# A change to a kernel

A Trainium2 kernel in raw Bass. Each change is traced through the code before it is run; then its result is given, and at the end why.

## The inputs

From the reference program:

~~~python
D_MODEL = 1024
BATCH = 1
SEQ = 256
DEPTH = 2
HEAD_DIM = 64
NA_HEADS = 8
DIFF_HEADS = 4
GQA_Q_HEADS = 8
GQA_KV_HEADS = 2
BRANCH_WIDTH = 512
N_BRANCHES = 3
D_FF = 2816
GRID_W = 64
NA_WIN_ROWS = 8
NA_WIN_COLS = 16
WINDOW = 128
BLOCK = 128
T5_BUCKETS = 32
T5_MAX_DIST = 128
T5_HEADS = DIFF_HEADS + GQA_Q_HEADS
NEG_INF = -1e30
EPS = 1e-6
PROJ_SPLITS = (
    NA_HEADS * HEAD_DIM, NA_HEADS * HEAD_DIM, NA_HEADS * HEAD_DIM,
    DIFF_HEADS * 2 * HEAD_DIM, DIFF_HEADS * 2 * HEAD_DIM, DIFF_HEADS * 2 * HEAD_DIM,
    GQA_Q_HEADS * HEAD_DIM, GQA_KV_HEADS * HEAD_DIM, GQA_KV_HEADS * HEAD_DIM,
)
W_IN_COLS = sum(PROJ_SPLITS)
PROJ_OFFSETS = tuple(sum(PROJ_SPLITS[:i + 1]) for i in range(len(PROJ_SPLITS) - 1))
CHUNK = 64
N_MEM = 256
N_A_LAYERS = DEPTH // 2
N_B_LAYERS = DEPTH - N_A_LAYERS
MAIN_WIDTH = 3 * D_MODEL // 4
MEM_WIDTH = D_MODEL // 4
MIX_WIDTH = MAIN_WIDTH + MEM_WIDTH
HG_HEAD_DIM = 128
HG_HEADS = MAIN_WIDTH // HG_HEAD_DIM
MEM_HEADS = 4
def setup_inputs(seed=0):
    out = dict(first_inputs(seed))
    for name, value in second_inputs(seed + 1).items():
        if name != "x":
            out[name + "_2"] = value
    return out
def setup_inputs(seed=0):
    import zlib
    import numpy as np
    out = dict(_drawn_inputs(seed))
    spreads = {}
    factors = {'b_gate': 8.0,
     'na_rpb': 3.627,
     'diff_subln_g': 3.693,
     'gqa_sink': 8.0,
     'ffn1_norm_2': 4.724,
     'mix_norm_2': 3.891,
     'mem_norm_2': 8.0,
     'mem_q_gain_2': 8.0,
     'mem_k_gain_2': 8.0,
     'hgrn_o_gain_2': 5.566,
     'fox_q_gain_2': 25.037,
     'kv_norm_2': 8.0,
     'fox_f_bias_2': 5.952,
     'fox_k_gain_2': 21.96,
     'ffn2_norm_2': 5.561}
    for name, (base, spread) in spreads.items():
        noise = np.random.default_rng([zlib.crc32(name.encode()), seed]).standard_normal(out[name].shape)
        drawn = base * np.exp(spread * noise) if base else spread * noise
        out[name] = __import__('jax').numpy.asarray(drawn.astype(out[name].dtype))
    for name, factor in factors.items():
        out[name] = (out[name] * factor).astype(out[name].dtype)
    return out
~~~

## The kernel

This version passes the check below. Parts that the changes do not touch are left out, as marked.

~~~python
import math
from contextlib import ExitStack
import numpy as np
import concourse.bass as bass
from concourse import mybir
F32 = mybir.dt.float32
F32R = mybir.dt.float32r
ALU = mybir.AluOpType
ACT = mybir.ActivationFunctionType
AX_X = mybir.AxisListType.X
P = 128
D_MODEL = 1024
SEQ = 256
DEPTH = 2
D_FF = 2816
KT = D_MODEL // P
FT = D_FF // P
TT = SEQ // P
HD = 64
# ... lines 20 to 27 left out
C_ID, C_BLK, C_PRE, C_ONE, C_NAM, C_SEG, C_LEFT, C_HM, C_CAUS, C_HOT, C_GM, C_END = np.cumsum(
    [0, P, P, P, P, GRID_W, 7 * P, P, 7 * HD, TT * SEQ, 512, 512]).tolist()
R_NORM, R_FINAL, R_FFN1, R_MIX, R_MEM, R_KV, R_FFN2 = 0, 48, 56, 72, 88, 104, 112
# ... lines 31 to 76 left out
        self.fill = [0] * 8
# ... lines 78 to 91 left out
def mixed_transformer(nc, A, C, out):
# ... lines 93 to 162 left out
    with ExitStack() as ctx:
        def sb(name, shape, dt=F32):
            return ctx.enter_context(nc.sbuf_tensor(name, shape, dt))
        def sem(name):
            return ctx.enter_context(nc.semaphore(name))
        ring_base = (nc.sbuf_base + 31) // 32 * 32
        sb("weights", [P, RING * SLOT + 8])
# ... lines 170 to 172 left out
        xT = sb("xT", [P, KT, SEQ])
# ... lines 174 to 177 left out
        accT = sb("accT", [P, 2, 2, SEQ])
        cst = sb("cst", [P, C_SEG])
        rows = sb("rows", [P, 2, P])
        cols = sb("cols", [P, 2, P])
        epsc = sb("epsc", [P, 1])
        memk = sb("memk", [P, DEPTH, 2, SEQ])
# ... lines 184 to 196 left out
        hll = nc.alloc_sbuf_tensor_at("hll", [P, 2, TT, P], F32R, offset=qn_base)
# ... lines 198 to 201 left out
        def at(name, off, shape, dt=F32):
            n = 4
            for s in shape[1:]:
                n *= s
            assert off + n <= ARENA - 32, (name, off + n)
            return nc.alloc_sbuf_tensor_at(name, shape, dt, offset=base + off)
        K = 1024
        natl = at("natl", 0, [P, 2, TT, D_MODEL])
        hot = at("hot", 16 * K, [P, 1024])
# ... lines 211 to 217 stand in the diff
        rstdm = at("rstdm", 74 * K, [P, SEQ])
        ssq = at("ssq", 81 * K, [P, 4])
        sqw = at("sqw", 56 * K, [P, 2, SEQ])
        rstdf = at("rstdf", 58 * K, [P, SEQ])
        onat = at("onat", 0, [P, TT, D_MODEL])
        act = at("act", 0, [P, FT, 2 * SEQ], F32R)
# ... lines 224 to 230 left out
        mrg = at("mrg", 59 * K, [P, KT, 2 * SEQ], F32R)
# ... lines 232 to 265 left out
        ps = ctx.enter_context(nc.psum_tensor("ps", [P, 8, 512], F32))
        ident, blk, pre, one = (cst[:, c:c + P] for c in (C_ID, C_BLK, C_PRE, C_ONE))
        gain = lambda tile, row: cols[:, tile, row:row + 1]
        raw_in = [sem(f"raw_in{i}") for i in range(RING)]
        hi_done, lo_done = sem("hi_done"), sem("lo_done")
        slot_done = sem("slot_done")
        acc_copied = sem("acc_copied")
        summed = sem("summed")
        acc_free = sem("acc_free")
        z_post = sem("z_post")
        gate_done = sem("gate_done")
        x_ready = sem("x_ready")
        sq_ready, sum_done, rstd_ready = sem("sq_ready"), sem("sum_done"), sem("rstd_ready")
        final_rstd = sem("final_rstd")
        h_hi, h_lo = sem("h_hi"), sem("h_lo")
# ... lines 281 to 284 left out
        filled = [sem(f"filled{i}") for i in range(8)]
        drained = [sem(f"drained{i}") for i in range(8)]
# ... lines 287 to 289 left out
        f_gate, lf_done = sem("f_gate"), sem("lf_done")
        hx_ready, hs_ready = sem("hx_ready"), sem("hs_ready")
        ho_sq, ho_rs, ho_n = sem("ho_sq"), sem("ho_rs"), sem("ho_n")
        hl_hi, seg_ready = sem("hl_hi"), sem("seg_ready")
        hs_half, hn_rs, hn_mul, hg_mul = sem("hs_half"), sem("hn_rs"), sem("hn_mul"), sem("hg_mul")
# ... lines 295 to 301 stand in the diff
        rows_turned, cols_in = sem("rows_turned"), sem("cols_in")
        ssq_done, diag_ready = sem("ssq_done"), sem("diag_ready")
        mk_sq, mk_rs = sem("mk_sq"), sem("mk_rs")
        small_exp = sem("small_exp")
        nat_turned, t5_done = sem("nat_turned"), sem("t5_done")
        lb_ready, fz_ready, fz_log, fl_ready = sem("lb_ready"), sem("fz_ready"), sem("fz_log"), sem("fl_ready")
        gate_out, gate_in = sem("gate_out"), sem("gate_in")
        o_ready, out_sem = sem("o_ready"), sem("out_sem")
        dve_link = sem("dve_link")
        block = ctx.enter_context(nc.Block())
        vecs = [(0, R_NORM, 0, A["norm_g"].rearrange("l j (k p) -> (l j k) p", p=P)),
# ... lines 313 to 319 stand in the diff
                (1, R_LB, 0, A["hgrn_lb_logits_2"].rearrange("l (k p) -> (l k) p", p=P)),
                (1, R_HG, 0, A["hgrn_o_gain_2"]),
                (1, R_SUB, 0, A["diff_subln_g"]),
                (1, R_FB, 116, A["fox_f_bias_2"].rearrange("(a n) -> a n", a=1))]
        for c in (0, HD):
            vecs += [(1, R_MQ, c, A["mem_q_gain_2"]), (1, R_MK, c, A["mem_k_gain_2"]), (1, R_FQ, c, A["fox_q_gain_2"]),
                     (1, R_FK, c, A["fox_k_gain_2"].rearrange("(a n) -> a n", a=1))]
        N_VEC = sum(v[0] for v in vecs) + 3
        def slot_sources(kind, arg, s):
            if kind == "start":
                return k_tiles(A["w_mem_kv_2"][s // 2])[:, :, SEQ * (s % 2):SEQ * (s % 2) + SEQ]
            if kind == "mix":
                w, s = (A["w_in"], s) if s < 15 else (A["w_gate"], s - 15)
# ... lines 333 to 344 left out
            if kind == "fox":
                c = SEQ * (6, 0, 1, 2, 3, 4, 5)[s]
                return k_tiles(A["w_in_b_2"][0])[:, :, c:c + SEQ]
# ... lines 348 to 354 left out
        @block.sync
        def _(sp):
            n = Place()
            def load(g, r, src):
                if not isinstance(g, int) or g >= RING:
# ... lines 360 to 367 stand in the diff
                if kind == "ffn":
                    w_gate, w_up, w_down = ffn_w[arg[0]]
                    def pair(i, j):
                        for m, w in enumerate((w_gate, w_up)):
                            load(n.g + 2 * i + m, (n.g + 2 * j + m) % RING, k_tiles(w)[:, :, bass.ds(i * SEQ, SEQ)])
                    ring_loop(sp, FT // 2, pair)
                    for s in range(FT // 2):
                        g = n.g + FT + s
                        load(g, g % RING, slot_sources("down", w_down, s))
# ... lines 377 to 385 stand in the diff
                sp.wait_ge(o_ready, 2 * t + 2)
                sp.dma_start(out[0].rearrange("(t p) d -> p t d", p=P)[:, t, :], onat[:, t, :]).then_inc(out_sem, 16)
            sp.wait_ge(out_sem, 16 * TT)
        @block.gpsimd
        def _(pool):
            n = Place()
            nc.gpsimd.memset(rows[:, :, :], 0.0).then_inc(zeroed, 1)
# ... lines 393 to 395 left out
            for tile, row, c, src in vecs:
                if tile == 1:
                    k, m = src.shape
                    pool.dma_start(rows[row:row + k, tile, c:c + m], src).then_inc(vec_in, 16)
            pool.dma_start(relb[:, :], A["rel_bias_table"]).then_inc(vec_in, 16)
            lam = A["diff_lambda"]
            pool.dma_start(lamp[:, :, :, :], bass.AP(lam.tensor, 0, [[0, P], [4 * HD, DEPTH], [HD, 4], [1, HD]])).then_inc(vec_in, 16)
            pool.dma_start(sinkc[:, :, :], bass.AP(A["gqa_sink"].tensor, 0, [[0, P], [8, DEPTH], [1, 8]])).then_inc(vec_in, 16)
            for l in range(DEPTH):
                pool.dma_start(rpbp[0:120, l, 48:79], A["na_rpb"][l].rearrange("h r c -> (h r) c")).then_inc(small_in, 16)
# ... lines 406 to 408 left out
            pool.dma_start(rpb_tab.rearrange("l r c -> r l c"), rpbp[0:120, :, :]).then_inc(tab_out, 16)
            pool.wait_ge(t5_done, 1)
            pool.dma_start(t5_tab, t5s[0:12, :]).then_inc(tab_out, 16)
            pool.wait_ge(tab_out, 32)
# ... lines 413 to 415 left out
            for kind, *arg in PLAN:
# ... lines 417 to 443 left out
                elif (kind, *arg[:1]) == ("ffn", 3):
                    pool.wait_ge(slot_done, n.g)
                    pool.dma_start(hcst[:, :], C[:, C_SEG:C_CAUS]).then_inc(hcst_in, 16)
                elif (kind, *arg[:1]) == ("ffn", 5):
                    pool.wait_ge(slot_done, n.g)
                    pool.dma_start(caus[:, :, :], C[:, C_CAUS:C_HOT].rearrange("p (a n) -> p a n", a=TT)).then_inc(hcst_in, 16)
                elif (kind, *arg[:1]) == ("ffn", 6):
# ... lines 451 to 453 left out
                    pool.dma_start(fb[:, 1], bass.AP(gate_tab.tensor, 0, [[0, P], [SEQ, 12], [1, SEQ]])).then_inc(gate_in, 16)
                n.g += SLOTS.get(kind, 0)
        @block.tensor
        def _(pe):
            n = Place()
            mm = nc.tensor.matmul
            def fill(b):
                if n.fill[b]:
                    pe.wait_ge(drained[b], n.fill[b])
                n.use(b)
            stats_due = []
            def statistics():
# ... lines 466 to 469 left out
                if what == "both":
                    mm(ps[:, 4, 0:SEQ], one, sqw[:, 0, :], start=True, stop=True)
                    mm(ps[:, 4, SEQ:], one, sq[:, 0, :], start=True, stop=True).then_inc(filled[4], 1)
# ... lines 473 to 478 left out
            def weights(g):
                pe.wait_ge(lo_done, g + 1)
            def acc_bank(e):
                if not isinstance(e, int) or e >= 2:
                    pe.wait_ge(summed, e - 1)
            def upper(dst, r, col, rhs, first):
                mm(dst, whi[:, r, col:col + P], rhs, start=first, stop=False, skip_group_check=True)
            def lower(dst, r, col, rhs, last):
                return mm(dst[:, 0:SEQ], wlo[:, r, col:col + P], rhs[:, 0:SEQ], start=False, stop=last, skip_group_check=True)
# ... lines 488 to 509 left out
            def token_slot(g, e, bank, src, hooks=None, waits=None):
                weights(g)
                acc_bank(e)
                for k in range(KT):
                    if waits:
                        waits(k)
                    w_hi, w_lo = (w[:, g % RING, k * SEQ:(k + 1) * SEQ] for w in (whi, wlo))
                    for t in range(TT):
                        dst = ps[:, bank, t * SEQ:(t + 1) * SEQ]
                        hi, lo = (src[:, k, b + t * P:b + (t + 1) * P] for b in (0, SEQ))
                        mm(dst, hi, w_hi, start=k == 0 and t == 0, stop=False, skip_group_check=True)
                        mm(dst, hi, w_lo, start=False, stop=False, skip_group_check=True)
                        last = mm(dst, lo, w_hi, start=False, stop=k == KT - 1, skip_group_check=True)
                    if hooks and k in hooks:
                        hooks[k]()
                last.then_inc(slot_done, 1)
# ... lines 526 to 533 left out
            def narrow_duo(g, rhs, waits, first):
# ... lines 535 to 541 left out
                for k in range(first, KT):
                    waits(k)
                    last = narrow((k,), g, 0, rhs)
                last.then_inc(slot_done, 1)
                narrow(range(4, KT), g + 1, 1, rhs).then_inc(slot_done, 1)
            def slot(g, gr, e, er, rhs, nts=(0, 1), hooks=None, waits=None):
                weights(g)
                acc_bank(e)
                for k in range(KT):
                    if waits:
                        waits(k)
                    last = part((k,), gr, er, rhs, nts)
                    if hooks and k in hooks:
                        hooks[k]()
                last.then_inc(slot_done, 1)
                if waits and stats_due:
                    statistics()
            def duo(g, e, rhs, waits, first, second=4, order=tuple(range(KT))):
# ... lines 560 to 562 left out
                for k in order[:first]:
                    waits(k)
# ... lines 565 to 570 left out
                for k in order[first:]:
                    waits(k)
                    last = part((k,), g, e, rhs, ends=ends)
                last.then_inc(slot_done, 1)
                part(order[second:], g + 1, e + 1, rhs, ends=ends).then_inc(slot_done, 1)
            def h_in(k):
                if k % 2 == 0:
                    pe.wait_ge(h_lo, 4 * (n.h - 1) + k // 2 + 1)
# ... lines 579 to 585 left out
            def qk_norm(src=qn, b=7):
# ... lines 587 to 589 left out
                mm(ps[:, b, :], blk, src[:, :, :].rearrange("p a n -> p (a n)"), start=True, stop=True).then_inc(filled[b], 1)
            def unit_steps(units, L, PT, queries, keys, values, ready):
# ... lines 592 to 621 left out
                def turn(u, c):
                    if 0 <= u < len(units) and not (c and units[u][0] == "diff"):
# ... lines 624 to 627 left out
                        for t in range(TT):
                            for a in range(TT):
                                last = nc.tensor.transpose(ps[:, b, t * SEQ + (1 - a) * P:t * SEQ + (2 - a) * P],
                                                           L[:, u % 2, c, a, t * P:(t + 1) * P], ident)
                        last.then_inc(filled[b], 1)
                        turned.setdefault(u, []).append((b, n.fill[b]))
                return mid, end, value_fill
            for kind, *arg in PLAN:
                if kind == "start":
                    def turn_in(i, j):
                        for k in (2 * j, 2 * j + 1):
                            for t in range(TT):
# ... lines 640 to 679 stand in the diff
                    n.h += 1
                elif kind == "ffn":
                    duo(n.g, n.e, h, h_in, 6)
                    if n.f == 0:
                        pe.wait_ge(mk_sq, 1)
                        for l, b in enumerate((7, 5)):
                            fill(b)
                            mm(ps[:, b, :], blk, qm[:, l].rearrange("p a n -> p (a n)"), start=True, stop=True).then_inc(filled[b], 1)
# ... lines 688 to 703 left out
                    for s in range(FT // 2):
                        weights(n.g + s)
                        r = (n.g + s) % RING
                        if s == 0:
                            for m in range(2):
                                pe.wait_ge(summed, n.e - 1 + m)
# ... lines 710 to 745 left out
                        last.then_inc(slot_done, 1)
# ... lines 747 to 749 left out
                elif kind == "mix":
                    e0 = n.e
                    def ready(k):
                        unit = MIX_UNITS[k][0]
                        pe.wait_ge(acc_free, e0 + {"na": 4, "diff": 10, "gqa": 15}[unit])
# ... lines 755 to 757 left out
                    for s in range(27):
                        step = MIX_STEPS.index(s) if s in MIX_STEPS else None
                        def between():
                            if s - 1 in V_SLOTS:
                                pe.wait_ge(acc_free, e0 + s)
# ... lines 763 to 804 left out
                elif kind == "out":
                    rhs, waits = (mrg, mrg, yh, yf)[arg[0]], h_in
                    if arg[0] == 2:
                        def waits(k):
# ... lines 809 to 858 left out
                elif kind == "hgrn":
                    e0 = n.e
                    turn_fill = {}
                    def head(what, hh, t):
# ... lines 863 to 910 left out
                        else:
                            root = hroot if hh == 1 else sq[:, 6:8, :]
# ... lines 913 to 931 left out
                    for s in range(2, 13):
                        if s == 2:
                            qk_norm()
                        hooks = {2 * p + 1: (lambda p=p: turn_at(s, p)) for p in range(3)}
# ... lines 936 to 956 left out
                elif kind == "fox":
                    q0 = n.q
# ... lines 959 to 1002 left out
                    for s in range(2, 7):
# ... lines 1004 to 1013 left out
                        hooks = {1: lambda: scores(i), 2: lambda: values(i - 2), 3: third,
                                 5: lambda: scores(i + 1), 6: lambda: values(i - 1)}
                        if s == 2:
                            hooks = {2: third, 3: lambda: qk_norm(sq[:, 6:8, :])}
# ... lines 1018 to 1032 left out
        def _(act_e):
            n = Place()
            fn = nc.scalar.activation
            guard = [None, None]
            def load_log():
                nc.scalar.preload_act_table_set("natural_log")
            def split(g, gr):
                if isinstance(g, int) and g >= TOTAL:
                    return
                act_e.wait_ge(raw_in[gr % RING], 4 * g + (16 - 4 * (gr % RING)))
                if not isinstance(g, int) or g >= RING:
                    act_e.wait_ge(slot_done, g - (RING - 1))
                fn(whi[:, gr % RING, :], raw[:, gr % RING, :], ACT.Copy).then_inc(hi_done, 1)
            stats_due = []
            def mean_log():
                n.use(4)
                act_e.wait_ge(filled[4], n.fill[4])
                if stats_due and stats_due[0] == "both":
                    fn(rstd[:, 0:SEQ], ps[:, 4, 0:SEQ], ACT.Ln, bias=gain(1, R_EPS), scale=1.0 / D_MODEL)
                    fn(rstdf[:, :], ps[:, 4, SEQ:], ACT.Ln, bias=epsc[:, 0:1], scale=1.0 / D_MODEL).then_inc(drained[4], 1)
                else:
                    m = SEQ + 2 if stats_due and stats_due[0] == "values" else SEQ
                    fn(rstd[:, 0:m], ps[:, 4, 0:m], ACT.Ln, bias=epsc[:, 0:1], scale=1.0 / D_MODEL).then_inc(drained[4], 1)
            def mean_root():
# ... lines 1057 to 1059 left out
                fn(rstd[:, 0:m], rstd[:, 0:m], ACT.Exp, scale=-0.5).then_inc(rstd_ready, 1)
                if what == "both":
                    fn(rstdf[:, :], rstdf[:, :], ACT.Exp, scale=-0.5).then_inc(final_rstd, 1)
            def norm_pair(j, row, x=None, src=xT, dst=h):
                act_e.wait_ge(x_ready, (n.x if x is None else x) + j + 1)
                for k in (2 * j, 2 * j + 1):
                    last = fn(dst[:, k, 0:SEQ], src[:, k, :], ACT.Copy, scale=gain(0, row + k))
                last.then_inc(h_hi, 1)
            def squares(j, x=None):
                act_e.wait_ge(x_ready, (n.x if x is None else x) + j + 1)
                fn(sq[:, 2 * j:2 * j + 2, :], xT[:, 2 * j:2 * j + 2, :], ACT.Square).then_inc(sq_ready, 1)
            def copy_out(g, c, e, er, only=None):
                if stats_due:
                    mean_log()
                if guard[c % 2]:
                    act_e.wait_ge(*guard[c % 2])
                act_e.wait_ge(slot_done, g + 1)
                b = 2 * (er % 2)
                if only is not None:
                    fn(accT[:, c % 2, only, :], ps[:, b + only, SEQ:], ACT.Copy).then_inc(acc_copied, 1)
                else:
                    fn(accT[:, c % 2, :, :], ps[:, b:b + 2, SEQ:], ACT.Copy).then_inc(acc_copied, 1)
                if stats_due:
                    mean_root()
            def token_out(g, bank, dst, scales):
                act_e.wait_ge(slot_done, g + 1)
                for t in range(TT):
                    last = fn(dst[:, t, :], ps[:, bank, t * SEQ:(t + 1) * SEQ], ACT.Copy, scale=scales[:, t:t + 1])
                last.then_inc(acc_copied, 1)
            def rsqrt(dst, srcs, width, drains, done):
                load_log()
                for b, (d, src) in zip(drains, srcs):
                    act_e.wait_ge(filled[b], n.fill[b])
                    fn(d, src, ACT.Ln, bias=epsc[:, 0:1], scale=1.0 / width).then_inc(drained[b], 1)
                for b in drains:
                    act_e.wait_ge(drained[b], n.fill[b])
                fn(dst, dst, ACT.Exp, scale=-0.5).then_inc(done, 1)
# ... lines 1097 to 1109 left out
            def rows_out(dst, src, b=6, scale=1.0):
                n.use(b)
                act_e.wait_ge(filled[b], n.fill[b])
                fn(dst, src, ACT.Copy, scale=scale).then_inc(drained[b], 1)
            def unit_steps(units, L, PT, y, ytile):
# ... lines 1115 to 1142 left out
                def end(k):
                    turned(k - 1, 0)
                    if 0 <= k - 2 < len(units):
                        u = k - 2
                        b = unit_banks(units[u][0], u)[2]
                        act_e.wait_ge(filled[b], n.use(b))
                        if units[u][0] == "diff":
                            fn(sq[:, u, :], ps[:, b, 0:SEQ], ACT.Copy).then_inc(drained[b], 1)
                        else:
# ... lines 1152 to 1157 stand in the diff
                    k, m = src.shape
# ... lines 1159 to 1192 stand in the diff
                    n.use(3)
                    n.use(5)
                    n.use(6)
                    split(5, 5)
                    token_out(3, 2, memv[:, 1], ssq)
                    guard[1] = (acc_free, 4)
                    fn(qm[:, 0], memk[:, 0], ACT.Square)
                    act_e.wait_ge(acc_free, 3)
                    fn(qm[:, 1], memk[:, 1], ACT.Square).then_inc(mk_sq, 1)
# ... lines 1202 to 1208 stand in the diff
                    stats_due.append(arg[0] if arg else "one")
                elif kind == "norm":
                    act_e.wait_ge(slot_done, n.g)
                    for j in range(4):
                        norm_pair(j, arg[0], n.x - 4)
                    n.h += 1
                elif kind == "normed":
                    n.h += 1
                elif kind == "ffn":
                    q0 = FT // 2 * n.f
                    for w in guard:
                        if w:
                            act_e.wait_ge(*w)
# ... lines 1222 to 1229 stand in the diff
                        fn(accT[:, c % 2], accT[:, c % 2], ACT.Silu).then_inc(silu_done, 1)
                        if not isinstance(i, int) or i or q0:
                            act_e.wait_ge(act_lo, q0 + i)
                        copy_out(g + 1, c + 1, e + 1, er + 1)
                        split(g + 2 + AHEAD, gr + 2 + AHEAD)
                        act_e.wait_ge(prod_ready, q0 + i + 1)
                        fn(act[:, bass.ds(2 * i, 2), 0:SEQ], accT[:, (c + 1) % 2], ACT.Copy).then_inc(act_hi, 1)
                        if not isinstance(i, int) or i < FT // 2 - 1:
                            copy_out(g + 2, c, e + 2, er)
                            split(g + 3 + AHEAD, gr + 3 + AHEAD)
# ... lines 1240 to 1245 stand in the diff
                        for l, b in enumerate((7, 5)):
                            n.use(b)
                            act_e.wait_ge(filled[b], n.fill[b])
                            fn(qm[:, l].rearrange("p a n -> p (a n)"), ps[:, b, :], ACT.Ln, bias=epsc[:, 0:1], scale=1.0 / HD)\
                                .then_inc(drained[b], 1)
                        for b in (7, 5):
                            act_e.wait_ge(drained[b], n.fill[b])
                        fn(qm[:, :], qm[:, :], ACT.Exp, scale=-0.5).then_inc(mk_rs, 1)
# ... lines 1254 to 1257 left out
                    if arg[0] == 6:
# ... lines 1259 to 1261 left out
                        fn(fz[:, 1, :], fz[:, 1, :], ACT.Exp, scale=-1.0).then_inc(fz_log, 1)
                        act_e.wait_ge(fz_log, 2)
                        load_log()
                        fn(fz[:, 1, :], fz[:, 1, :], ACT.Ln, bias=one[:, 0:1]).then_inc(fz_log, 1)
                        roots = ((sq[:, 6:8, :], 7), (qn, 5))
                        for d, b in roots:
                            act_e.wait_ge(filled[b], n.use(b))
                            fn(d[:, :, :].rearrange("p a n -> p (a n)"), ps[:, b, :], ACT.Ln, bias=epsc[:, 0:1],
                               scale=1.0 / HD).then_inc(drained[b], 1)
                        for d, b in roots:
                            act_e.wait_ge(drained[b], n.fill[b])
                            fn(d[:, :, :], d[:, :, :], ACT.Exp, scale=-0.5).then_inc(qn_rs, 1)
# ... lines 1274 to 1294 left out
                elif kind == "mix":
                    l = arg[0]
                    mid, end = unit_steps(MIX_UNITS, Lmix, PTmix, ymix, lambda k: k)
                    def gate(s):
                        if s >= 15:
                            t = accT[:, (n.c + s) % 2]
                            act_e.wait_ge(acc_free, n.e + s + 1)
# ... lines 1302 to 1307 left out
                    for s in range(27):
# ... lines 1309 to 1316 left out
                        if s in TOKEN_SLOTS:
                            v = TOKEN_SLOTS[s] * P
                            act_e.wait_ge(rstd_ready, n.n)
# ... lines 1320 to 1330 left out
                elif kind == "branch":
                    Lw = Lmix[:, 0].rearrange("p c a n -> p (c a n)")
                    for s in range(6):
# ... lines 1334 to 1340 left out
                        if s == 2:
                            act_e.wait_ge(ho_n, n.o)
                            fn(ymix[:, 4:8, 0:SEQ], sq[:, 4:8, :], ACT.Copy).then_inc(y_hi, 1)
# ... lines 1344 to 1375 left out
                elif kind == "hgrn":
                    def head(what, hh, t):
# ... lines 1378 to 1391 left out
                        elif what == "sums":
# ... lines 1393 to 1395 left out
                            root = hroot if hh // 2 == 1 else sq[:, 6:8, :]
# ... lines 1397 to 1400 left out
                        else:
                            root = hroot if hh == 1 else sq[:, 6:8, :]
# ... lines 1403 to 1421 left out
                    for s in range(13):
# ... lines 1423 to 1449 left out
                        if s == 1:
# ... lines 1451 to 1453 left out
                            fn(qn[:, :, :].rearrange("p a n -> p (a n)"), ps[:, b, :], ACT.Ln, bias=epsc[:, 0:1],
                               scale=1.0 / HD).then_inc(drained[b], 1)
# ... lines 1456 to 1491 left out
                elif kind == "fox":
# ... lines 1493 to 1533 left out
                    for s in range(7):
# ... lines 1535 to 1542 left out
                        elif s == 2:
                            load_log()
                            for d, b in ((qn, 3), (sq[:, 6:8, :], 7)):
                                act_e.wait_ge(filled[b], n.use(b))
                                fn(d[:, :, :].rearrange("p a n -> p (a n)"), ps[:, b, :], ACT.Ln, bias=epsc[:, 0:1],
                                   scale=1.0 / HD).then_inc(drained[b], 1)
# ... lines 1549 to 1580 left out
        def _(dve):
# ... lines 1582 to 1587 left out
            def split(g, gr):
                if isinstance(g, int) and g >= TOTAL:
                    return
                dve.wait_ge(hi_done, g + 1)
                v.tensor_tensor(wlo[:, gr % RING, :], raw[:, gr % RING, :], whi[:, gr % RING, :].bitcast(F32), ALU.subtract)\
                    .then_inc(lo_done, 1)
            def acc(er):
                return ps[:, 2 * (er % 2):2 * (er % 2) + 2, 0:SEQ]
            def add_up(dst, c, e, er, cr=None, scaled=True, root=None):
                dve.wait_ge(acc_copied, c + 1)
                v.tensor_tensor(dst, acc(er), accT[:, (c if cr is None else cr) % 2], ALU.add).then_inc(summed, 1)
                dve.wait_ge(summed, e + 1)
                if not scaled:
                    return
                if root is None:
                    dve.wait_ge(rstd_ready, n.n)
                v.tensor_tensor(dst, dst, rstd2 if root is None else root, ALU.mult).then_inc(acc_free, 1)
            def token_taken(c, e):
                dve.wait_ge(acc_copied, c + 1)
                dve.wait_ge(summed, e)
                v.memset(tick[:, 0:1], 0.0).then_inc(summed, 1)
                dve.wait_ge(acc_free, e)
                v.memset(tick[:, 1:2], 0.0).then_inc(acc_free, 1)
            rstd2 = bass.AP(rstd[:, :].tensor, rstd[:, :].offset, [rstd[:, :].ap[0], [0, 2], [1, SEQ]])
            def norm_pair(j, row, src=xT, dst=h):
                dve.wait_ge(h_hi, 4 * n.h + j + 1)
                for k in (2 * j, 2 * j + 1):
                    last = v.scalar_tensor_tensor(dst[:, k, SEQ:], src[:, k, :], gain(0, row + k), dst[:, k, 0:SEQ].bitcast(F32),
                                                  ALU.mult, ALU.subtract)
                last.then_inc(h_lo, 1)
# ... lines 1618 to 1642 left out
            def unit_steps(units, L, y, ytile, layer=0):
                turned, logits_fill = {}, {}
                def mid(k):
                    if 0 <= k - 3 < len(units) and units[k - 3][0] not in ("diff", "mem"):
                        lower_part(k - 3)
                    if k < len(units):
                        kind, j, _ = units[k]
                        banks = unit_banks(kind, k)[0]
                        for c, b in enumerate(banks):
# ... lines 1652 to 1677 left out
                            if kind == "gqa":
# ... lines 1679 to 1682 left out
                                v.tensor_scalar(esnk[:, k % 2, c, :], m, sink, None, ALU.subtract).then_inc(l_ready, 1)
# ... lines 1684 to 1724 left out
            def small_vectors():
# ... lines 1726 to 1740 left out
                link(v.memset(cols[:, 1, R_EPS:R_EPS + 1], EPS * EPS))
                lb = cols[:, 1, R_LB:R_LB + 6]
                v.tensor_tensor(lbc[:, 0, :], lb, lb, ALU.subtract).then_inc(lb_ready, 1)
                dve.wait_ge(mk_rs, 1)
                for l in range(DEPTH):
                    v.scalar_tensor_tensor(memk[:, l], memk[:, l], gain(1, R_MK + l), qm[:, l], ALU.mult, ALU.mult)
# ... lines 1747 to 1749 left out
                link(v.tensor_tensor(lbc[:, 2, :], lbc[:, 1, :], lbc[:, 1, :], ALU.subtract))
                link(v.tensor_scalar(lbc[:, 3, :], lbc[:, 2, :], -1.0, 1.0, ALU.mult, ALU.add))
                for l in range(DEPTH):
                    lam_init = 0.8 - 0.6 * math.exp(-0.3 * l)
                    link(v.tensor_tensor(lamw[:, l, 4:5], lamw[:, l, 3:4], lamw[:, l, 2:3], ALU.subtract))
# ... lines 1755 to 1797 stand in the diff
                    n.use(5)
                    dve.wait_ge(filled[5], 1)
                    v.scalar_tensor_tensor(t5s[0:12, :], ps[0:12, 5, :], 1.0 / SCALE, hot[0:12, 512:1024],
# ... lines 1801 to 1817 stand in the diff
                elif kind == "norm":
                    for j in range(4):
                        norm_pair(j, arg[0])
                    n.h += 1
                elif kind == "normed":
                    n.h += 1
                elif kind == "ffn":
                    q0 = FT // 2 * n.f
                    b0, b1 = accT[:, n.c % 2], accT[:, (n.c + 1) % 2]
                    def gate_sums(i):
                        add_up(b0, n.c + 2 * i, n.e + 2 * i, n.e, n.c)
                    def pair(i, j):
                        g, gr = n.g + 2 * i, n.g + 2 * j
                        add_up(b1, n.c + 2 * i + 1, n.e + 2 * i + 1, n.e + 1, n.c + 1)
                        dve.wait_ge(acc_free, n.e + 2 * i + 2)
                        dve.wait_ge(silu_done, q0 + i + 1)
                        v.tensor_tensor(b1, b0, b1, ALU.mult).then_inc(prod_ready, 1)
                        split(g + 2 + AHEAD, gr + 2 + AHEAD)
                        dve.wait_ge(act_hi, q0 + i + 1)
                        a_t = act[:, bass.ds(2 * i, 2), :]
                        v.tensor_tensor(a_t[:, :, SEQ:], b1, a_t[:, :, 0:SEQ].bitcast(F32), ALU.subtract).then_inc(act_lo, 1)
# ... lines 1839 to 1847 left out
                    if arg[0] == 6:
                        dve.wait_ge(fz_log, 3)
                        v.tensor_tensor_scan(fz[:, 0, :], fz[:, 2, :], fz[:, 1, :], 0.0, ALU.add, ALU.subtract).then_inc(fl_ready, 1)
# ... lines 1851 to 1866 left out
                    for s in range(FT // 2):
# ... lines 1868 to 1875 left out
                        if arg[0] == 6 and s in (6, 7, 8, 9):
                            if s == 6:
                                dve.wait_ge(drained[6], gates_turned)
                                dve.wait_ge(hcst_in, 32)
                                dve.wait_ge(gate_in, 16)
                            gate_rows(range(3 * s - 18, 3 * s - 15))
                        if arg[0] == 4 and s == 6:
                            dve.wait_ge(hcst_in, 16)
# ... lines 1884 to 1886 left out
                        if arg[0] == 4 and 1 <= s <= 4:
# ... lines 1888 to 1891 left out
                            ins.then_inc(x_ready, 1)
                            n.x += 1
                        if s in (5, 10):
                            dve.wait_ge(x_ready, n.x + 2 * (s // 5) - 2)
                            pair = (s // 5 * 2 - 2, s // 5 * 2 - 1)
                            for j in pair:
                                if j < 3:
                                    dve.wait_ge(down_done, 3 * (n.f - 1) + j + 1)
                                else:
                                    dve.wait_ge(slot_done, n.g + s + 1)
# ... lines 1902 to 1905 left out
                                v.scalar_tensor_tensor(x2, ps[:, b:b + 2, 0:SEQ], 0.5, t, ALU.mult, ALU.add).then_inc(x_ready, 1)
# ... lines 1907 to 2042 left out
                elif kind == "hgrn":
# ... lines 2044 to 2086 left out
                    def normed(p):
                        dve.wait_ge(hn_rs, p + 1)
                        root = hroot if p == 1 else sq[:, 6:8, :]
# ... lines 2090 to 2337 left out
~~~

## The check

Each version is built for the chip and then run in the instruction-level simulator with its race detector on. The run must end, and the outputs must be finite and agree with the reference within bounds. A version can fail by a data race, a semaphore race, a deadlock, NaN or inf, wrong values, a read of memory that it has not written, or a refusal by the build. The simulator fills memory that was never written with NaN and refuses most reads of bytes that still belong to an earlier tile.

## Change 1, to the kernel above

~~~diff
--- before.py
+++ after.py
@@ -211,7 +211,8 @@
         t5s = at("t5s", 20 * K, [P, 512])
         rpbp = at("rpbp", 22 * K, [P, DEPTH, P])
         hm = at("hm", 24 * K, [P, DEPTH, KT, 2 * SEQ], F32R)
-        xm = at("xm", 56 * K, [P, KT, SEQ])
+        gmr = at("gmr", 56 * K, [16, P])
+        gmem = at("gmem", 57 * K, [P, 16])
         qm = at("qm", 64 * K, [P, DEPTH, 2, SEQ])
         junk = at("junk", 68 * K, [P, D_MODEL])
         diag = at("diag", 72 * K, [P, 4, P])
@@ -295,7 +296,8 @@
         bias_in = [sem(f"bias_in{i}") for i in range(4)]
         bias_masked = sem("bias_masked")
         nat_in = [sem("nat_in0"), sem("nat_in1")]
-        cst_in, hot_in, hcst_in = sem("cst_in"), sem("hot_in"), sem("hcst_in")
+        id_in, cst_in, hot_in, hcst_in = sem("id_in"), sem("cst_in"), sem("hot_in"), sem("hcst_in")
+        gmr_in, gm_turned, gm_in = sem("gmr_in"), sem("gm_turned"), sem("gm_in")
         vec_in, gain_in = sem("vec_in"), sem("gain_in")
         tab_out = sem("tab_out")
         zeroed, small_in = sem("zeroed"), sem("small_in")
@@ -313,7 +315,6 @@
                 (0, R_FINAL, 0, A["final_g"].rearrange("(k p) -> k p", p=P)),
                 (0, R_FFN1, 0, A["ffn1_norm_2"].rearrange("l (k p) -> (l k) p", p=P)),
                 (0, R_MIX, 0, A["mix_norm_2"].rearrange("l (k p) -> (l k) p", p=P)),
-                (0, R_MEM, 0, A["mem_norm_2"].rearrange("l (k p) -> (l k) p", p=P)),
                 (0, R_KV, 0, A["kv_norm_2"].rearrange("(k p) -> k p", p=P)),
                 (0, R_FFN2, 0, A["ffn2_norm_2"].rearrange("l (k p) -> (l k) p", p=P)),
                 (1, R_BG, 0, A["b_gate"].rearrange("l (k p) -> (l k) p", p=P)),
@@ -360,8 +361,8 @@
                     sp.wait_ge(slot_done, g - (RING - 1))
                 dst = raw[:, r, :].rearrange("p (k n) -> p k n", k=src.shape[1])
                 sp.dma_start(dst, src).then_inc(raw_in[r], 16)
+            sp.dma_start(cst[:, C_ID:C_ID + P], C[:, C_ID:C_ID + P]).then_inc(id_in, 16)
             sp.dma_start(natl[:, 0], A["mem_2"][0].rearrange("(t p) d -> p t d", p=P)).then_inc(nat_in[0], 16)
-            sp.dma_start(cst[:, :], C[:, 0:C_SEG]).then_inc(cst_in, 16)
             for kind, *arg in PLAN:
                 if kind not in SLOTS:
                     continue
@@ -377,9 +378,10 @@
                 else:
                     for s in range(SLOTS[kind]):
                         load(n.g + s, (n.g + s) % RING, slot_sources(kind, arg[0] if arg else 0, s))
-                        if kind == "start" and s == 0:
+                        if kind == "start" and s == 2:
                             sp.dma_start(natl[:, 1], A["x"][0].rearrange("(t p) d -> p t d", p=P)).then_inc(nat_in[1], 16)
-                        if kind == "start" and s == 1:
+                            sp.dma_start(cst[:, C_BLK:C_SEG], C[:, C_BLK:C_SEG]).then_inc(cst_in, 16)
+                        if kind == "start" and s == 3:
                             sp.dma_start(hot[:, :], C[:, C_HOT:C_END]).then_inc(hot_in, 16)
                 n.g += SLOTS[kind]
             for t in range(TT):
@@ -640,40 +642,51 @@
                                 last = nc.tensor.transpose(ps[:, 4 + j, (k % 2) * SEQ + t * P:(k % 2) * SEQ + (t + 1) * P],
                                                            natl[:, i, t, k * P:(k + 1) * P], ident)
                         last.then_inc(nat_turned, 1)
-                    pe.wait_ge(cst_in, 16)
+                    pe.wait_ge(id_in, 16)
+                    pe.wait_ge(gmr_in, 16)
+                    nc.tensor.transpose(ps[:, 3, 0:16], gmr[:, :], ident[0:16, 0:16]).then_inc(gm_turned, 1)
                     pe.wait_ge(nat_in[0], 16)
-                    turn_in(0, 0)
-                    turn_in(0, 1)
-                    pe.wait_ge(gain_in, 16 * (len(vecs) + 3 - N_VEC))
-                    nc.tensor.transpose(ps[:, 3, 0:P], rows[:, 0, :], ident).then_inc(rows_turned, 1)
-                    turn_in(0, 2)
-                    turn_in(0, 3)
+                    for j in range(4):
+                        turn_in(0, j)
+                    pe.wait_ge(hi_done, 1)
                     n.h = 1
-                    slot(0, 0, 0, 0, hm[:, 0], waits=h_in)
-                    pe.wait_ge(cols_in, 1)
-                    pe.wait_ge(diag_ready, 1)
-                    fill(3)
-                    mm(ps[:, 3, :], one, diag[:, :, :].rearrange("p a n -> p (a n)"), start=True, stop=True).then_inc(filled[3], 1)
-                    pe.wait_ge(nat_in[1], 16)
-                    pe.wait_ge(x_ready, 4)
-                    for j in range(4):
-                        turn_in(1, j)
+                    for k in range(KT):
+                        h_in(k)
+                        for nt in range(2):
+                            upper(ps[:, nt, :], 0, k * SEQ + nt * P, hm[:, 0, k, :], k == 0)
+                    weights(0)
+                    for k in range(KT):
+                        for nt in range(2):
+                            last = lower(ps[:, nt, :], 0, k * SEQ + nt * P, hm[:, 0, k, :], k == KT - 1)
+                    last.then_inc(slot_done, 1)
+                    def turn_x():
+                        pe.wait_ge(gain_in, 16 * (len(vecs) + 3 - N_VEC))
+                        nc.tensor.transpose(ps[:, 3, P:2 * P], rows[:, 0, :], ident).then_inc(rows_turned, 1)
+                        pe.wait_ge(h_lo, 8)
+                        pe.wait_ge(nat_in[1], 16)
+                        for j in range(4):
+                            turn_in(1, j)
+                    def token_factors():
+                        pe.wait_ge(cols_in, 1)
+                        pe.wait_ge(cst_in, 16)
+                        pe.wait_ge(diag_ready, 1)
+                        fill(3)
+                        mm(ps[:, 3, :], one, diag[:, :, :].rearrange("p a n -> p (a n)"), start=True, stop=True).then_inc(filled[3], 1)
                     def later_vectors():
-                        pe.wait_ge(x_ready, 8)
+                        pe.wait_ge(x_ready, 4)
                         pe.wait_ge(vec_in, 16 * N_VEC)
                         fill(6)
                         nc.tensor.transpose(ps[:, 6, 0:P], rows[:, 1, :], ident).then_inc(filled[6], 1)
                         pe.wait_ge(hot_in, 16)
                         fill(5)
                         mm(ps[0:12, 5, :], relb[:, :], hot[0:32, 0:512], start=True, stop=True).then_inc(filled[5], 1)
-                    pe.wait_ge(drained[3], 1)
-                    token_slot(1, 1, 2, hm[:, 0], {5: later_vectors})
+                    token_slot(1, 1, 2, hm[:, 0], {5: turn_x})
                     n.h = 2
-                    slot(2, 2, 2, 2, hm[:, 1], waits=h_in)
-                    token_slot(3, 3, 2, hm[:, 1])
+                    slot(2, 2, 2, 2, hm[:, 1], hooks={4: token_factors}, waits=h_in)
+                    token_slot(3, 3, 2, hm[:, 1], {3: later_vectors})
                     n.h = 3
                     n.g = n.e = 4
-                    n.x = 8
+                    n.x = 4
                 elif kind == "stats":
                     stats_due.append(arg[0] if arg else "one")
                 elif kind in ("norm", "normed"):
@@ -1152,6 +1165,7 @@
                             fn(y[:, ytile(u), 0:SEQ], ps[:, b, 0:SEQ], ACT.Copy).then_inc(y_hi, 1)
                     turned(k - 1, 1)
                 return mid, end
+            act_e.dma_start(gmr[:, :], A["mem_norm_2"].rearrange("l (k p) -> (l k) p", p=P)).then_inc(gmr_in, 16)
             act_e.wait_ge(zeroed, 3)
             for tile, row, c, src in vecs:
                 if tile == 0:
@@ -1159,34 +1173,43 @@
                     act_e.dma_start(rows[row:row + k, tile, c:c + m], src).then_inc(gain_in, 16)
             for kind, *arg in PLAN:
                 if kind == "start":
-                    def token_sums(i):
+                    def token_sums(i, ts=range(TT)):
                         act_e.wait_ge(nat_in[i], 16)
-                        for t in range(TT):
+                        for t in ts:
                             fn(junk[:, :], natl[:, i, t, :], ACT.Square, accum_out=ssq[:, 2 * i + t:2 * i + t + 1]).then_inc(ssq_done, 1)
                             act_e.wait_ge(ssq_done, 2 * i + t + 1)
-                    token_sums(0)
-                    act_e.wait_ge(cols_in, 1)
-                    norm_pair(0, R_MEM, 0, xm, hm[:, 0])
+                    def mem_pair(l, j):
+                        act_e.wait_ge(nat_turned, j + 1)
+                        if l:
+                            act_e.wait_ge(h_lo, j + 1)
+                        for i in range(2):
+                            k = 2 * j + i
+                            last = fn(hm[:, l, k, 0:SEQ], ps[:, 4 + j, i * SEQ:(i + 1) * SEQ], ACT.Copy,
+                                      scale=gmem[:, KT * l + k:KT * l + k + 1])
+                        last.then_inc(h_hi, 1)
+                    token_sums(0, range(1))
+                    act_e.wait_ge(gm_in, 1)
+                    for j in range(4):
+                        mem_pair(0, j)
                     split(0, 0)
-                    for j in range(1, 4):
-                        norm_pair(j, R_MEM, 0, xm, hm[:, 0])
+                    token_sums(0, range(1, 2))
                     split(1, 1)
+                    for j in range(4):
+                        mem_pair(1, j)
+                    split(2, 2)
+                    copy_out(0, 0, 0, 0)
                     token_sums(1)
                     load_log()
                     fn(ssq[:, :], ssq[:, :], ACT.Ln, bias=epsc[:, 0:1], scale=1.0 / D_MODEL).then_inc(ssq_done, 1)
                     act_e.wait_ge(ssq_done, 5)
                     fn(ssq[:, :], ssq[:, :], ACT.Exp, scale=-0.5).then_inc(ssq_done, 1)
-                    split(2, 2)
-                    copy_out(0, 0, 0, 0)
-                    guard[0] = (acc_free, 1)
-                    for j in range(4):
-                        norm_pair(j, R_MEM + KT, 0, xm, hm[:, 1])
                     split(3, 3)
                     act_e.wait_ge(ssq_done, 6)
                     token_out(1, 2, memv[:, 0], ssq)
-                    guard[1] = (acc_free, 2)
+                    guard[0] = (acc_free, 1)
+                    act_e.wait_ge(cols_in, 1)
                     for j in range(4):
-                        norm_pair(j, R_NORM, 4)
+                        norm_pair(j, R_NORM, 0)
                     copy_out(2, 2, 2, 2)
                     guard[0] = (acc_free, 3)
                     split(4, 4)
@@ -1202,7 +1225,7 @@
                     n.h = 3
                     n.n = 1
                     n.g = n.e = n.c = 4
-                    n.x = 8
+                    n.x = 4
                 elif kind == "stats":
                     n.n += 1
                     load_log()
@@ -1222,8 +1245,6 @@
                     guard[:] = [None, None]
                     if q0:
                         act_e.wait_ge(act_lo, q0)
-                    else:
-                        act_e.wait_ge(tab_out, 32)
                     def pair(i, j):
                         g, gr, e, er, c = n.g + 2 * i, n.g + 2 * j, n.e + 2 * i, n.e, n.c
                         act_e.wait_ge(acc_free, e + 1)
@@ -1240,6 +1261,8 @@
                     split(n.g + AHEAD, n.g + AHEAD)
                     copy_out(n.g, n.c, n.e, n.e)
                     split(n.g + 1 + AHEAD, n.g + 1 + AHEAD)
+                    if not q0:
+                        act_e.wait_ge(tab_out, 32)
                     ring_loop(act_e, FT // 2, pair, peel=0 if q0 else 2)
                     if n.f == 0:
                         load_log()
@@ -1755,43 +1778,56 @@
                     link(v.tensor_scalar(lamw[:, l, 4:5], lamw[:, l, 4:5], -lam_init, None, ALU.add))
             for kind, *arg in PLAN:
                 if kind == "start":
-                    def take(j, i, dst):
-                        dve.wait_ge(nat_turned, 4 * i + j + 1)
-                        v.tensor_copy(dst[:, 2 * j:2 * j + 2, :].rearrange("p a n -> p (a n)"), ps[:, 4 + j, :]).then_inc(x_ready, 1)
-                        dve.wait_ge(x_ready, 4 * i + j + 1)
-                    take(0, 0, xm)
-                    take(1, 0, xm)
+                    def mem_pair(l, j):
+                        dve.wait_ge(h_hi, 4 * l + j + 1)
+                        for i in range(2):
+                            k = 2 * j + i
+                            last = v.scalar_tensor_tensor(hm[:, l, k, SEQ:], ps[:, 4 + j, i * SEQ:(i + 1) * SEQ],
+                                                          gmem[:, KT * l + k:KT * l + k + 1],
+                                                          hm[:, l, k, 0:SEQ].bitcast(F32), ALU.mult, ALU.subtract)
+                        last.then_inc(h_lo, 1)
+                    def take(j):
+                        dve.wait_ge(nat_turned, 4 + j + 1)
+                        v.tensor_copy(xT[:, 2 * j:2 * j + 2, :].rearrange("p a n -> p (a n)"), ps[:, 4 + j, :]).then_inc(x_ready, 1)
+                    dve.wait_ge(gm_turned, 1)
+                    v.tensor_copy(gmem[:, :], ps[:, 3, 0:16]).then_inc(gm_in, 1)
+                    dve.wait_ge(gm_in, 1)
+                    for j in range(4):
+                        mem_pair(0, j)
+                    split(0, 0)
+                    split(1, 1)
+                    for j in range(4):
+                        mem_pair(1, j)
+                    split(2, 2)
+                    dve.wait_ge(acc_copied, 1)
+                    v.tensor_tensor(memk[:, 0], acc(0), accT[:, 0], ALU.add).then_inc(summed, 1)
                     dve.wait_ge(rows_turned, 1)
-                    v.tensor_copy(cols[:, 0, :], ps[:, 3, 0:P]).then_inc(cols_in, 1)
-                    take(2, 0, xm)
-                    take(3, 0, xm)
-                    dve.wait_ge(cols_in, 1)
-                    norm_pair(0, R_MEM, xm, hm[:, 0])
-                    split(0, 0)
-                    for j in range(1, 4):
-                        norm_pair(j, R_MEM, xm, hm[:, 0])
-                    n.h = 1
-                    split(1, 1)
+                    v.tensor_copy(cols[:, 0, :], ps[:, 3, P:2 * P]).then_inc(cols_in, 1)
+                    for j in range(4):
+                        take(j)
                     dve.wait_ge(ssq_done, 6)
                     for i in range(4):
                         last = v.tensor_scalar(diag[:, i, :], ident, ssq[:, i:i + 1], None, ALU.mult)
                     last.then_inc(diag_ready, 1)
-                    split(2, 2)
+                    split(3, 3)
                     n.use(3)
                     dve.wait_ge(filled[3], 1)
                     v.tensor_copy(rstdm[:, :], ps[:, 3, 0:SEQ])
                     v.tensor_copy(rstd[:, 0:SEQ], ps[:, 3, SEQ:]).then_inc(rstd_ready, 1)
+                    n.n = 1
+                    dve.wait_ge(rstd_ready, 1)
+                    rstdm2 = bass.AP(rstdm[:, :].tensor, rstdm[:, :].offset, [rstdm[:, :].ap[0], [0, 2], [1, SEQ]])
                     v.memset(ssum[:, 0, 0, :], 0.0).then_inc(drained[3], 1)
-                    n.n = 1
+                    dve.wait_ge(summed, 1)
+                    v.tensor_tensor(memk[:, 0], memk[:, 0], rstdm2, ALU.mult).then_inc(acc_free, 1)
+                    token_taken(1, 1)
+                    dve.wait_ge(cols_in, 1)
+                    n.h = 2
                     for j in range(4):
-                        take(j, 1, xT)
-                    rstdm2 = bass.AP(rstdm[:, :].tensor, rstdm[:, :].offset, [rstdm[:, :].ap[0], [0, 2], [1, SEQ]])
-                    add_up(memk[:, 0], 0, 0, 0, root=rstdm2)
-                    for j in range(4):
-                        norm_pair(j, R_MEM + KT, xm, hm[:, 1])
-                    n.h = 2
-                    split(3, 3)
-                    token_taken(1, 1)
+                        norm_pair(j, R_NORM)
+                    n.h = 3
+                    add_up(memk[:, 1], 2, 2, 2, root=rstdm2)
+                    split(4, 4)
                     n.use(6)
                     dve.wait_ge(filled[6], 1)
                     v.tensor_copy(cols[:, 1, :], ps[:, 6, 0:P]).then_inc(drained[6], 1)
@@ -1801,17 +1837,12 @@
                                            ALU.mult, ALU.add).then_inc(t5_done, 1)
                     v.memset(ssum[:, 0, 1, :], 0.0).then_inc(drained[5], 1)
                     dve.wait_ge(drained[6], 1)
-                    for j in range(4):
-                        norm_pair(j, R_NORM)
-                    n.h = 3
-                    add_up(memk[:, 1], 2, 2, 2, root=rstdm2)
-                    split(4, 4)
                     split(5, 5)
                     token_taken(3, 3)
                     n.use(7)
                     n.use(5)
                     n.g = n.e = n.c = 4
-                    n.x = 8
+                    n.x = 4
                 elif kind == "stats":
                     n.use(4)
                     n.n += 1
~~~

### Trace

1. Hunks in order.
- Arena: `xm` (56K, 8 KiB) goes. `gmr` (56K, 512 B) and `gmem` (57K, 64 B) come.
- Semaphores `id_in`, `gmr_in`, `gm_turned`, `gm_in` are added.
- `vecs` loses the R_MEM entry.
- SP: the identity load goes first; the rest of `cst`, `natl[:,1]` and `hot` move later.
- PE start: `gmr` is transposed into bank 3, slot 0 is split into uppers then lowers, `turn_x` and `token_factors` become hooks, and the hook `later_vectors` moves to slot 3.
- ACT: a `gmr` DMA, `mem_pair` from PSUM, a new order, and `n.x` 4.
- ACT ffn: the `tab_out` wait moves behind two splits and one `copy_out`.
- DVE start: `mem_pair`, `take`, a split `add_up`, a new order, and `n.x` 4.

2. Placement. `hm` takes 2·8·512·4 = 32 KiB, so it spans 24K to 56K. `gmr` ends at 56.5K, `gmem` lies at 57K to 57K+64, and `qm` starts at 64K. `sqw` (56K) and `rstdf` (58K) share the old `xm` range but serve the "both" statistics, which come after start. `act` is 22·512·4 = 44 KiB and stays below 44K. No live bytes are shared among the printed names.

3. Who writes `gmr` before the transpose? ACT issues the DMA with `gmr_in` +16, and PE waits for 16 there and on `id_in`. The source is 2·8 = 16 rows of 128. In is [16,128], identity is `ident[0:16, 0:16]`, out is `ps[:, 3, 0:16]`; shapes agree. DVE waits `gm_turned` 1, copies `gmem`, and increments `gm_in`. Both ACT and DVE wait for it.

4. Does the lost vector break counts? `N_VEC` counts tile 1 entries plus 3, so `len(vecs) + 3 - N_VEC` is exactly the number of tile 0 entries. ACT issues one DMA for each. Rows 88 to 103 keep the memset zero, so the transpose reads written memory. `mem_pair` takes its gains from `gmem`.

5. Banks 4 to 7, where ACT and DVE must not meet in one bank. For l=0, j=0, ACT waits `nat_turned` 1, reads bank 4, and gives `h_hi` 1. DVE waits `h_hi` 1, reads bank 4, and gives `h_lo` 1. For l=1, j=0, ACT waits `h_lo` 1 and DVE waits `h_hi` 5. For j=3 the values are `h_hi` 4, `h_lo` 4, then `h_hi` 8. In every bank the reads alternate under a wait. PE rewrites these banks in `turn_x` after `h_lo` 8, which follows every ACT and DVE read.

6. Operands of `mem_pair`: in0 is PSUM, the scalar and in1 are SBUF, the output is SBUF. The Trainium skill's PSUM page allows a VectorE instruction one tensor input from PSUM, and pointer scalars do not count. Legal.

7. Slot 0 by hand. PE waits `hi_done` 1, then `h_in(k)` with `n.h` = 1 waits `h_lo` 1 to 4 at k = 0, 2, 4, 6. `upper` starts banks 0 and 1 at k=0 and covers all 512 columns with hi and lo activations. `weights(0)` then waits `lo_done` 1, and `lower` adds into columns 0:256 with no start. The three products are complete and `slot_done` becomes 1. Is there a cycle? DVE's `split(0, 0)` needs only ACT's `split(0, 0)`, which follows ACT's four pairs. None.

8. Bank 3. The first write is columns 0:16, read by DVE before `gm_in`. `turn_x` writes P:2P in slot 1 at k=5; `h_lo` waits already passed by PE come after the DVE copy, so it is ordered. DVE reads it after `rows_turned` and gives `cols_in`. `token_factors` waits `cols_in` before overwriting the bank; `fill(3)` has count 0 and adds no wait. It also waits `cst_in` before using `one`.

9. Could the hook in slot 2 at k=4 deadlock? It needs `diag_ready`: DVE's takes (`nat_turned` 5 to 8, already issued in slot 1) and `ssq_done` 6. ACT reaches 6 after `copy_out(0)` (`slot_done` 1) and `nat_in[1]`. Before that, slot 2 needs `summed` 1 (`acc_copied` 1) and `lo_done` 3. None depends on slot 2 finishing. SP issues the `natl[:,1]` and `cst` loads after the load of s=2. The expression 4·g + 16 − 4·(g%RING) fits a ring of 4, and SP's `load` waits for `slot_done` only when `g >= RING`, so slots 0 to 3 load with no wait.

10. ACT sums. `ssq_done` goes 1 (t=0), 2 (t=1), 3, 4, then 5 for Ln and 6 for Exp. Each `junk` rewrite follows a wait. DVE's `diag` waits for 6.

11. Accumulators. `acc_copied`: slot 0 gives 1, `token_out(1)` 2, `copy_out(2)` 3, token 3 gives 4. `summed`: the `memk[:,0]` add gives 1, `token_taken(1, 1)` 2, slot 2 gives 3, then 4. `acc_free` follows the same numbers: the multiply waits `rstd_ready` 1 and `summed` 1, then gives 1. Slot 3 reuses bank 2 after `summed` 2, hence after `token_out` read it. `copy_out(2)` rewrites `accT[:,0]` under guard `(acc_free, 1)`. That wait also protects ACT's Square of `memk[:, 0]`, as the multiply has finished.

12. `x_ready` now totals 4. ACT's `norm_pair(j, R_NORM, 0)` waits 1 to 4 and gives `h_hi` 9 to 12. DVE with `n.h` = 2 waits the same and gives `h_lo` 9 to 12, which PE's `n.h` = 3 expects. DVE's removed self-wait in `take` is replaced through ACT's `x_ready` wait and `h_hi`. All three engines set `n.x` = 4. Waits on `x_ready` in left-out lines cannot be checked.

13. `later_vectors` in slot 3, k=3: banks 5 and 6 held x transposes; `x_ready` 4 means all takes are done. DVE by then has passed `token_taken(1, 1)`, and its `add_up` of slot 2 needs `slot_done` 3, already reached. Then `filled[6]` and `filled[5]` serve it. DVE's `split(4, 4)` precedes these and needs ACT's `split(4, 4)`: `slot_done` 1 and the reload of ring slot 0. ACT gets there after the norm pairs and `copy_out(2)`. No cycle.

14. Moved `tab_out` wait. It protects `t5s` and `rpbp` (20K to 23K) from `act`. The splits write `whi` and `copy_out` writes `accT`, both outside the arena as printed. The first `act` write is in `pair`, after the wait; DVE's `act` write follows `act_hi`. PE's read of `hot` precedes `t5_done`, so it is covered too.

15. Users of the later `cst` columns: PE waits `cst_in` in slot 2, and the printed later users follow PE's results. DVE's `ident` in `diag` is ordered by `gm_turned`, which follows `id_in`.

16. No fault is found in the printed lines. The riskiest new access is the shared reading of banks 4 to 7 by ACT and DVE followed by PE's rewrite; `act_e.wait_ge(h_lo, j + 1)` and `pe.wait_ge(h_lo, 8)` close it. What remains is a left-out line with a fixed `x_ready` count, or an unseen tensor at 56K. The forecast is a pass.

Verdict before the run: it passes the check (chance of passing: 86 in 100).

### Result

The version passed the check. It also gave the right result on a Trainium2 chip.

## Why change 1 passed

A near version failed with a data race:

~~~text
PsumBankConflict: PSUM bank conflict (core 0): Activation READ(ps) and the earlier DVE READ(ps) both use PSUM bank 4, partitions 0-31, and nothing orders them: the earlier instruction is DVE instruction #3 and engine Activation is only synchronized with DVE instructions through #1.
[cut]
~~~

From that version to this one:

~~~diff
--- before.py
+++ after.py
@@ -1181,4 +1181,6 @@
                     def mem_pair(l, j):
                         act_e.wait_ge(nat_turned, j + 1)
+                        if l:
+                            act_e.wait_ge(h_lo, j + 1)
                         for i in range(2):
                             k = 2 * j + i
~~~

`mem_pair(0, j)` and `mem_pair(1, j)` read the same PSUM bank `4 + j` from ACT and again from DVE. ACT runs ahead: between its l=0 and l=1 pairs it has only `split(0, 0)`, one `token_sums` and `split(1, 1)`, and none of these waits for DVE. `act_e.wait_ge(nat_turned, j + 1)` is already met by PE's transposes. So without a further wait, ACT's `mem_pair(1, 0)` can read bank 4 while DVE's `mem_pair(0, 0)` still reads it.

The version has `if l: act_e.wait_ge(h_lo, j + 1)`. DVE raises `h_lo` to `j + 1` on its last read of bank `4 + j` for l=0, so ACT's second read starts after it. The reverse order holds by `dve.wait_ge(h_hi, 4 * l + j + 1)`.

The near version lacks only that wait. Its message names an Activation read and an earlier DVE read of bank 4, with Activation synchronized with DVE only through #1; #1 is likely the copy into `gmem`, and #3 the second instruction of DVE's first pair.

The rule is in the message and in the Trainium skill's page on PSUM: two engines on one bank and quadrant collide, reads against reads included. PE's rewrite is held by `pe.wait_ge(h_lo, 8)`.

The trace in hindsight. The forecast was right. Step 5 decided it: it walks ACT and DVE through banks 4 to 7, gets `h_hi` 1, `h_lo` 1, then `h_hi` 5 for j=0, and ends with `h_lo` 8 before PE's rewrite; the values recount. Step 16 names this same access as the riskiest and quotes the very wait that the near version lacks. The recounts of `ssq_done` to 6, `acc_copied` to 4, `x_ready` to 4 and `h_lo` 9 to 12 also hold.

Step 12 left open the unseen waits on `x_ready`, and step 16 an unseen tensor at 56K; the pass settles both for the checker. Step 15 covers only printed users of the later `cst` columns.

To carry over. When a change lets ACT and DVE both read one PSUM bank and quadrant directly, in more than one round, check each direction in each round: the engine that runs ahead needs a wait that covers the other's last read there, since two reads collide too.
